# Rework of the SSD decay-matrix evaluation, the order of the attention output projection beside it, and the arenas that hold the SSD output halves

A Trainium2 kernel in Tile, reviewed for correctness before it was run.

## The reference

~~~python
import math
import jax, jax.numpy as jnp
from jax import lax
import numpy as np
D_MODEL = 1024
BATCH = 1
SEQ = 1024
DEPTH = 1
CHUNK = 64
Q_BLOCK = 128
EPS = 1e-6
ATTN_HEADS = 16
HEAD_DIM = 64
Q_RANK = 256
KV_RANK = 128
IDX_HEADS = 16
IDX_DIM = 64
TOPK_MAX = 256
NUM_BUCKETS = 32
MAX_DISTANCE = 128
D_INNER = 2 * D_MODEL
SSD_HEADDIM = 64
SSD_HEADS = D_INNER // SSD_HEADDIM
SSD_GROUPS = 8
D_STATE = 128
CONV_W = 4
CONV_DIM = D_INNER + 2 * SSD_GROUPS * D_STATE
D_FF = -(-8 * D_MODEL // (3 * 256)) * 256
IN_SIZES = [Q_RANK, KV_RANK, IDX_DIM, IDX_HEADS, D_INNER, CONV_DIM, SSD_HEADS, D_MODEL, D_MODEL]
IN_COLS = int(sum(IN_SIZES))
IN_SPLITS = [int(v) for v in np.cumsum(IN_SIZES)[:-1]]
kernel_name = "hybrid_dsa_ssd_gated_block"
def rmsnorm(x, w):
    x32 = x.astype(jnp.float32)
    y = x32 * lax.rsqrt(jnp.mean(x32 * x32, axis=-1, keepdims=True) + EPS)
    return (y * w.astype(jnp.float32)).astype(x.dtype)
def t5_bucket(rel):
    half = NUM_BUCKETS // 2
    max_exact = half // 2
    side = jnp.where(rel > 0, half, 0)
    n = jnp.abs(rel)
    large = max_exact + (jnp.log(jnp.maximum(n, max_exact).astype(jnp.float32) / max_exact)
                         / math.log(MAX_DISTANCE / max_exact) * (half - max_exact)).astype(jnp.int32)
    large = jnp.minimum(large, half - 1)
    return side + jnp.where(n < max_exact, n, large)
def sparse_mla_attention(q_lat, kv_lat, k_idx_raw, w_idx_raw, positions,
                         q_norm, kv_norm, w_uq, w_uv, w_qidx, kidx_norm, rel_bias):
    Bsz, L, _ = q_lat.shape
    nb = L // Q_BLOCK
    k_sel_n = min(TOPK_MAX, L // 4)
    qn = rmsnorm(q_lat, q_norm)
    q = (qn @ w_uq).reshape(Bsz, L, ATTN_HEADS, KV_RANK)
    q_idx = (qn @ w_qidx).reshape(Bsz, L, IDX_HEADS, IDX_DIM)
    kv = rmsnorm(kv_lat, kv_norm)
    k_idx = rmsnorm(k_idx_raw, kidx_norm)
    w_idx = w_idx_raw * (IDX_HEADS ** -0.5 * IDX_DIM ** -0.5)
    key_chunk = positions // CHUNK
    scale = KV_RANK ** -0.5
    def to_blocks(a):
        return jnp.moveaxis(a.reshape((Bsz, nb, Q_BLOCK) + a.shape[2:]), 1, 0)
    def block_fn(args):
        q_b, qi_b, w_b, pos_b = args
        q_chunk = pos_b // CHUNK
        rel = jax.nn.relu(jnp.einsum('bqhd,bsd->bqhs', qi_b, k_idx).astype(jnp.float32))
        iscore = jnp.einsum('bqh,bqhs->bqs', w_b.astype(jnp.float32), rel)
        admissible = key_chunk[:, None, :] <= q_chunk[:, :, None]
        iscore = jnp.where(admissible, iscore, -jnp.inf)
        _, idx = lax.top_k(iscore, k_sel_n)
        kv_sel = jax.vmap(lambda kv_b, i_b: kv_b[i_b])(kv, idx)
        pos_sel = jax.vmap(lambda p_b, i_b: p_b[i_b])(positions, idx)
        valid = (pos_sel // CHUNK) <= q_chunk[..., None]
        bias = rel_bias[t5_bucket(pos_sel - pos_b[..., None])]
        logits = jnp.einsum('bqhc,bqkc->bhqk', q_b, kv_sel).astype(jnp.float32) * scale
        logits = logits + jnp.transpose(bias, (0, 3, 1, 2)).astype(jnp.float32)
        logits = jnp.where(valid[:, None], logits, -jnp.inf)
        probs = jax.nn.softmax(logits, axis=-1).astype(kv_sel.dtype)
        return jnp.einsum('bhqk,bqkc->bqhc', probs, kv_sel)
    o = lax.map(block_fn, (to_blocks(q), to_blocks(q_idx), to_blocks(w_idx), to_blocks(positions)))
    o = jnp.moveaxis(o, 0, 1).reshape(Bsz, L, ATTN_HEADS, KV_RANK)
    o = jnp.einsum('blhc,hcd->blhd', o, w_uv)
    return o.reshape(Bsz, L, ATTN_HEADS * HEAD_DIM)
def ssd_mixer(z, xbc, dt_raw, conv_w, conv_b, dt_bias, a_log, d_skip, ssd_norm):
    Bsz, L, _ = xbc.shape
    nc = L // CHUNK
    R = SSD_HEADS // SSD_GROUPS
    xbc = lax.conv_general_dilated(xbc, conv_w[:, None, :], window_strides=(1,),
                                   padding=[(CONV_W - 1, 0)],
                                   dimension_numbers=('NWC', 'WIO', 'NWC'),
                                   feature_group_count=CONV_DIM) + conv_b
    xbc = jax.nn.silu(xbc)
    xs, Bm, Cm = jnp.split(xbc, [D_INNER, D_INNER + SSD_GROUPS * D_STATE], axis=-1)
    dt = jax.nn.softplus((dt_raw + dt_bias).astype(jnp.float32))
    A = -jnp.exp(a_log.astype(jnp.float32))
    xh = xs.reshape(Bsz, L, SSD_HEADS, SSD_HEADDIM)
    X = (xh * dt[..., None]).reshape(Bsz, nc, CHUNK, SSD_GROUPS, R, SSD_HEADDIM)
    Bc = Bm.reshape(Bsz, nc, CHUNK, SSD_GROUPS, D_STATE)
    Cc = Cm.reshape(Bsz, nc, CHUNK, SSD_GROUPS, D_STATE)
    dA = (dt * A).reshape(Bsz, nc, CHUNK, SSD_GROUPS, R).transpose(0, 1, 3, 4, 2)
    a_cum = jnp.cumsum(dA, axis=-1)
    causal = jnp.tril(jnp.ones((CHUNK, CHUNK), dtype=bool))
    seg = jnp.where(causal, a_cum[..., :, None] - a_cum[..., None, :], -jnp.inf)
    Lmat = jnp.exp(seg)
    CB = jnp.einsum('bclgn,bcsgn->bcgls', Cc, Bc)
    y_diag = jnp.einsum('bcgls,bcgrls,bcsgrp->bclgrp', CB, Lmat, X)
    decay = jnp.exp(a_cum[..., -1:] - a_cum)
    states = jnp.einsum('bclgn,bcgrl,bclgrp->bcgrpn', Bc, decay, X)
    chunk_decay = jnp.exp(a_cum[..., -1])
    def step(h, inp):
        s_c, d_c = inp
        return h * d_c[..., None, None] + s_c, h
    h0 = jnp.zeros_like(states[:, 0])
    _, prev = lax.scan(step, h0, (jnp.moveaxis(states, 1, 0), jnp.moveaxis(chunk_decay, 1, 0)))
    prev = jnp.moveaxis(prev, 0, 1)
    y_off = jnp.einsum('bclgn,bcgrpn,bcgrl->bclgrp', Cc, prev, jnp.exp(a_cum))
    y = (y_diag + y_off).reshape(Bsz, L, SSD_HEADS, SSD_HEADDIM) + d_skip[:, None] * xh
    y = y.reshape(Bsz, L, D_INNER)
    return rmsnorm(y * jax.nn.silu(z), ssd_norm)
def setup_inputs(seed: int = 0) -> dict:
    key = jax.random.key(seed)
    ks = jax.random.split(key, 32)
    nrm = lambda k, shape, s: jax.random.normal(k, shape, jnp.float32) * s
    gain = lambda k, n: 1.0 + 0.05 * jax.random.normal(k, (n,), jnp.float32)
    offset = jax.random.randint(ks[2], (BATCH, 1), 0, 16) * CHUNK
    positions = (offset + jnp.arange(SEQ, dtype=jnp.int32)[None, :]).astype(jnp.int32)
    dt0 = jnp.exp(jax.random.uniform(ks[20], (SSD_HEADS,), jnp.float32, math.log(1e-3), math.log(1e-1)))
    return {
        "x": nrm(ks[0], (BATCH, SEQ, D_MODEL), 1.0),
        "c": nrm(ks[1], (BATCH, D_MODEL), 1.0),
        "positions": positions,
        "ada_w": nrm(ks[3], (D_MODEL, 6 * D_MODEL), 0.5 * D_MODEL ** -0.5),
        "ada_b": nrm(ks[4], (6 * D_MODEL,), 0.02),
        "pre_norm_mix": gain(ks[5], D_MODEL),
        "post_norm_mix": gain(ks[6], D_MODEL),
        "pre_norm_ffn": gain(ks[7], D_MODEL),
        "post_norm_ffn": gain(ks[8], D_MODEL),
        "w_in": nrm(ks[9], (D_MODEL, IN_COLS), D_MODEL ** -0.5),
        "q_norm": gain(ks[10], Q_RANK),
        "kv_norm": gain(ks[11], KV_RANK),
        "w_uq": nrm(ks[12], (Q_RANK, ATTN_HEADS * KV_RANK), Q_RANK ** -0.5),
        "w_uv": nrm(ks[13], (ATTN_HEADS, KV_RANK, HEAD_DIM), KV_RANK ** -0.5),
        "rel_bias": nrm(ks[14], (NUM_BUCKETS, ATTN_HEADS), 0.3),
        "w_qidx": nrm(ks[15], (Q_RANK, IDX_HEADS * IDX_DIM), Q_RANK ** -0.5),
        "kidx_norm": gain(ks[16], IDX_DIM),
        "conv_w": nrm(ks[17], (CONV_W, CONV_DIM), CONV_W ** -0.5),
        "conv_b": nrm(ks[18], (CONV_DIM,), 0.02),
        "dt_bias": dt0 + jnp.log(-jnp.expm1(-dt0)),
        "a_log": jnp.log(jax.random.uniform(ks[21], (SSD_HEADS,), jnp.float32, 1.0, 16.0)),
        "d_skip": 1.0 + 0.1 * jax.random.normal(ks[22], (SSD_HEADS,), jnp.float32),
        "ssd_norm": gain(ks[23], D_INNER),
        "w_o_attn": nrm(ks[24], (ATTN_HEADS * HEAD_DIM, D_MODEL), (ATTN_HEADS * HEAD_DIM) ** -0.5),
        "w_o_ssd": nrm(ks[25], (D_INNER, D_MODEL), D_INNER ** -0.5),
        "w_out": nrm(ks[26], (D_MODEL, D_MODEL), D_MODEL ** -0.5),
        "w_ffn_in": nrm(ks[27], (D_MODEL, 2 * D_FF), D_MODEL ** -0.5),
        "w_ffn_out": nrm(ks[28], (D_FF, D_MODEL), D_FF ** -0.5),
    }
def reference(x, c, positions, ada_w, ada_b, pre_norm_mix, post_norm_mix, pre_norm_ffn,
              post_norm_ffn, w_in, q_norm, kv_norm, w_uq, w_uv, rel_bias, w_qidx, kidx_norm,
              conv_w, conv_b, dt_bias, a_log, d_skip, ssd_norm, w_o_attn, w_o_ssd, w_out,
              w_ffn_in, w_ffn_out):
    mod = (jax.nn.silu(c) @ ada_w + ada_b)[:, None, :]
    shift_m, scale_m, gate_m, shift_f, scale_f, gate_f = jnp.split(mod, 6, axis=-1)
    for _ in range(DEPTH):
        h = rmsnorm(x, pre_norm_mix) * (1.0 + scale_m) + shift_m
        proj = h @ w_in
        q_lat, kv_lat, k_idx, w_idx, z, xbc, dt_raw, g_a, g_b = jnp.split(proj, IN_SPLITS, axis=-1)
        y_a = sparse_mla_attention(q_lat, kv_lat, k_idx, w_idx, positions, q_norm, kv_norm,
                                   w_uq, w_uv, w_qidx, kidx_norm, rel_bias) @ w_o_attn
        y_b = ssd_mixer(z, xbc, dt_raw, conv_w, conv_b, dt_bias, a_log, d_skip, ssd_norm) @ w_o_ssd
        mix = (jax.nn.sigmoid(g_a) * y_a + jax.nn.sigmoid(g_b) * y_b) @ w_out
        x = x + gate_m * rmsnorm(mix, post_norm_mix)
        h2 = rmsnorm(x, pre_norm_ffn) * (1.0 + scale_f) + shift_f
        u_gate, u_up = jnp.split(h2 @ w_ffn_in, 2, axis=-1)
        f = (jax.nn.silu(u_gate) * u_up) @ w_ffn_out
        x = x + gate_f * rmsnorm(f, post_norm_ffn)
    return x
_drawn_inputs = setup_inputs
def setup_inputs(seed=0):
    import zlib
    import numpy as np
    out = dict(_drawn_inputs(seed))
    spreads = {}
    factors = {'post_norm_mix': 3.443,
     'pre_norm_ffn': 2.9,
     'post_norm_ffn': 4.255,
     'q_norm': 8.0,
     'kv_norm': 8.0,
     'rel_bias': 8.0,
     'w_qidx': 2.943,
     'kidx_norm': 8.0,
     'conv_b': 7.777,
     'd_skip': 4.653,
     'ssd_norm': 11.379}
    for name, (base, spread) in spreads.items():
        noise = np.random.default_rng([zlib.crc32(name.encode()), seed]).standard_normal(out[name].shape)
        drawn = base * np.exp(spread * noise) if base else spread * noise
        out[name] = __import__('jax').numpy.asarray(drawn.astype(out[name].dtype))
    for name, factor in factors.items():
        out[name] = (out[name] * factor).astype(out[name].dtype)
    return out
~~~

## The kernel before

This version passed the check below.

Parts that the change does not touch are left out, as marked.

~~~python
import math
from contextlib import ExitStack, contextmanager
from itertools import zip_longest
import numpy as np
import concourse.bass as bass
import concourse.tile as tile
from concourse import mybir
F32 = mybir.dt.float32
F32R = mybir.dt.float32r
BF = mybir.dt.bfloat16
AF = mybir.ActivationFunctionType
OP = mybir.AluOpType
AX = mybir.AxisListType
P = 128
D = 1024
L = 1024
KT = D // P
NT = L // P
EPS = 1e-6
Q_RANK, KV_RANK, HEADS, HD = 256, 128, 16, 64
TOPK = 256
D_INNER, SSD_HEADS, GROUPS = 2048, 32, 8
D_FF = 2816
FT = D_FF // P
NEG = -1e30
BIGGEST = float(np.finfo(np.float32).max)
LOWEST = -BIGGEST
QC = 256
ORDERED = (mybir.EngineType.PE, mybir.EngineType.Activation, mybir.EngineType.DVE)
FILL = "xxxxx" + "z" * 16 + "a" * 8 + "XXX"
HP_FIRST = 3
LEAD = 1.5
U_ORDER = (0, 2, 1, 3)
ATT_ORDER = ()
NCH = L // QC
LAST = ((0, 0, 512), (1, 0, 256), (1, 256, 256))
FFN_GROUPS = [4, 4, 4, 4, 3, 3]
EARLY = 18
COLS = {}
_n = 0
for _name, _w in (("ada_b", 48), ("pre_mix", 8), ("post_mix", 8), ("pre_ffn", 8), ("post_ffn", 8),
                  ("q_norm", 2), ("kv_norm", 1), ("kidx_norm", 1), ("conv_b", 32), ("cw0", 32),
                  ("cw1", 32), ("cw2", 32), ("cw3", 32), ("ssd_norm", 16), ("c", 8)):
    COLS[_name] = (_n, _w)
    _n += _w
NVEC = _n
TC = dict(schedule_with_timeline_sim=True)
class Arena:
    def __init__(self, ctx, tc, tag, slots, cols):
        self.pool = ctx.enter_context(tc.tile_pool(name="arena" + tag, bufs=slots))
        self.slots, self.tag, self.cols = slots, tag, cols
    def __call__(self, name, shape=None, dt=F32):
        return self.pool.tile(list(shape or (P, self.cols)), dt, name=name, tag=self.tag, bufs=self.slots)
def build(tc, a, dbg=None, stop=99, slots=None):
    nc = tc.nc
    V, S, G, T, SP = nc.vector, nc.scalar, nc.gpsimd, nc.tensor, nc.sync
    ctx = ExitStack()
    n_slots = dict(H=32, Q=26, R=8, EV=9, raw=4, hi=3, lo=3)
    n_slots.update(slots or {})
    con = ctx.enter_context(tc.tile_pool(name="con", bufs=1))
    sm = ctx.enter_context(tc.tile_pool(name="sm", bufs=2))
    wp = ctx.enter_context(tc.tile_pool(name="wp", bufs=2))
    vp = ctx.enter_context(tc.tile_pool(name="vp", bufs=1))
    H_ = Arena(ctx, tc, "H", n_slots["H"], 512)
    Q = Arena(ctx, tc, "Q", n_slots["Q"], 512)
    R = Arena(ctx, tc, "R", n_slots["R"], 1024)
    EV = Arena(ctx, tc, "EV", n_slots["EV"], 512)
    pd = ctx.enter_context(tc.tile_pool(name="pd", bufs=3, space=bass.MemoryType.PSUM))
    ps = ctx.enter_context(tc.tile_pool(name="ps", bufs=5, space=bass.MemoryType.PSUM))
    dr = ctx.enter_context(tc.tile_pool(name="dr", bufs=1, space=bass.MemoryType.DRAM))
    def bank_d(name):
        return pd.tile([P, 512], F32, name=name, tag="d", bufs=3)
    def bank(name):
        return ps.tile([P, 512], F32, name=name, tag="s", bufs=5)
    def f(x):
        return x.bitcast(F32)
    def half(b):
        return slice(512 * b, 512 * b + 512)
    BS = (0, 1)
    ALL = slice(0, 512)
# ... lines 81 to 86 left out
    def in_order(*engines):
        traced = nc.cur_bb.bb.instructions
        n = len(traced)
        last = traced[-1]
        yield
        n = next(k for k in reversed(range(len(traced))) if traced[k] is last) + 1
        prev = {}
        for i in traced[n:]:
            if i.engine in engines:
                if i.engine in prev:
                    tc.add_manual_dep(i, prev[i.engine], mybir.DependencyInfo(
                        mybir.DependencyClass.NoSync, mybir.DependencyReason.DATA), reason="in_order")
                prev[i.engine] = i.name
    barrier = {}
    def behind(ins):
        i = ins.ins
        if i.engine in barrier:
            tc.add_manual_dep(i, barrier[i.engine], mybir.DependencyInfo(
                mybir.DependencyClass.NoSync, mybir.DependencyReason.DATA), reason="behind")
    class Stream:
        def __init__(self, tag, width, raw_bufs, hi_bufs, lo_bufs, ahead):
            self.q, self.used, self.tiles, self.ahead = [], 0, [], ahead
            self.tag, self.width, self.bufs = tag, width, (raw_bufs, hi_bufs, lo_bufs)
        def plan(self, items):
            self.q.extend(items)
        def tile(self, part, dt):
            return wp.tile([P, self.width, P], dt, name=self.tag + "raw hi lo".split()[part],
                           tag=self.tag + str(part), bufs=self.bufs[part])
        def load(self):
            src, kt = self.q[len(self.tiles)]
            raw, hi, lo = self.tile(0, F32), self.tile(1, F32R), self.tile(2, F32R)
# ... lines 118 to 121 left out
        def next(self):
            self.used += 1
            while len(self.tiles) < min(self.used - 1 + self.ahead, len(self.q)):
                self.load()
            return self.tiles[self.used - 1]
    W = Stream("w", 4, n_slots["raw"], n_slots["hi"], n_slots["lo"], n_slots["hi"] - 1)
    def small_weights(src):
        raw, hi, lo = (wp.tile([P, 4, P], dt, name=tag, tag=tag, bufs=1)
                       for tag, dt in (("uraw", F32), ("uh", F32R), ("ul", F32R)))
        behind(SP.dma_start(raw, src))
        behind(S.activation(hi, raw, AF.Copy))
        behind(G.tensor_tensor(lo, raw, f(hi), op=OP.subtract))
        return hi, lo
    def col_tile(w):
        kt = w.shape[1]
        return [(w[:, k:k + min(4, kt - k)], min(4, kt - k)) for k in range(0, kt, 4)]
    vec = con.tile([P, NVEC], F32, name="vec")
    SP.dma_start(vec, a["vec"])
# ... lines 140 to 142 left out
    ident = con.tile([P, P], F32, name="ident")
    mask384 = con.tile([P, 384], F32, name="mask384")
    tri = mask384[:, 0:128]
    dtb = con.tile([P, 32], F32, name="dtb")
    alb = con.tile([P, 32], F32, name="alb")
    dsk = con.tile([P, 16], F32, name="dsk")
    ones = con.tile([P, P], F32, name="ones")
    V.memset(ones, 1.0)
    nhalf = con.tile([P, 8], F32, name="nhalf")
    V.memset(nhalf, -0.5)
    onec = ones[:, 0:1]
    dmask = con.tile([P, 2 * P], BF, name="dmask")
    V.memset(dmask, 0.0)
    V.memset(dmask[0:64, 192:256], NEG)
    d_sga = dr.tile([KT, P, L], F32, name="d_sga")
    d_gb = dr.tile([KT, P, L], F32, name="d_gb")
    d_att = dr.tile([KT, P, L], F32, name="d_att")
    d_ya = dr.tile([KT, P, L], F32, name="d_ya")
    d_z = dr.tile([16, P, L], F32, name="d_z")
    d_bc = dr.tile([GROUPS, 2, P, L], F32, name="d_bc")
    d_xs = dr.tile([16, P, L], F32, name="d_xs")
    d_y = dr.tile([16, P, L], F32, name="d_y")
    d_x1 = dr.tile([KT, P, L], F32, name="d_x1")
    d_a = dr.tile([FT, P, L], F32, name="d_a")
    d_p1 = dr.tile([EARLY, 2, P, 512], F32, name="d_p1")
    d_ac = dr.tile([NCH, SSD_HEADS, QC], F32, name="d_ac")
    d_ea = dr.tile([NCH, SSD_HEADS, QC], F32, name="d_ea")
    d_tbl = dr.tile([16, 384], F32, name="d_tbl")
    d_skew = dr.tile([16, P, 384], F32, name="d_skew")
    d_v = dr.tile([8, P, 8, P], F32, name="d_v")
    def dense(outs, pcs, xs):
        for pi, ((hi, lo), k0, ks) in enumerate(pcs):
            for o, b, sl in outs:
                for i, k in enumerate(ks):
                    for wt, xi in ((hi, 0), (hi, 1), (lo, 0)):
                        T.matmul(o, wt[:, k0 + i, :], xs[k][xi][b][:, sl],
                                 start=pi == 0 and i == 0 and wt is hi and xi == 0,
                                 stop=pi == len(pcs) - 1 and i == len(ks) - 1 and wt is lo)
    def dense_steps(o, b, w, xs, n=6):
        i = 0
        for (hi, lo), k0, ks in w:
            for j, k in enumerate(ks):
                for wt, xi in ((hi, 0), (hi, 1), (lo, 0)):
                    T.matmul(o, wt[:, k0 + j, :], xs[k][xi][b], start=i == 0, stop=i == 23)
                    i += 1
                    if i % n == 0 and i < 24:
                        yield
    def wpieces(ks, n=4):
        return [(W.next(), 0, ks[i:i + n]) for i in range(0, len(ks), n)]
    def split_to(src, hi, lo, lo_eng=None):
        S.activation(hi, src, AF.Copy)
        (lo_eng or V).tensor_tensor(lo, src, f(hi), op=OP.subtract)
    def split(alloc, src, name, shape=None, lo_eng=None):
        hi = alloc(name + "h", shape, F32R)
        lo = alloc(name + "l", shape, F32R)
        split_to(src, hi, lo, lo_eng)
        return hi, lo
    def rstd(sqs, n, rows=P, nt=4):
# ... lines 201 to 205 left out
        v = sm.tile([P, 8], F32, name="v")
        V.tensor_scalar(v[:, :nt], p8[:, :nt], 1.0 / n, EPS, op0=OP.mult, op1=OP.add)
        r = sm.tile([P, 8], F32, name="r")
# ... lines 209 to 217 left out
    cs = con.tile([P, 8], F32, name="cs")
    S.activation(cs, col("c", 0, 8), AF.Silu)
    mod = con.tile([P, 48], F32, name="mod")
    amul = con.tile([P, 8], F32, name="amul")
# ... lines 222 to 225 left out
    cs32 = sm.tile([P, 8, 32], F32, name="cs32", tag="r2", bufs=1)
    V.memset(cs32, 0.0)
    V.tensor_copy(cs32[:, :, 0:1], cs[:, :, None])
    def ada_mm(k, ts):
# ... lines 230 to 234 left out
        acc = sm.tile([P, 256], F32, name="adaacc", tag="rb", bufs=1)
# ... lines 236 to 243 left out
    def ada_slow(j):
        acc = sm.tile([P, P], F32, name="adas", bufs=4)
        ts = [wp.tile([P, 4, P], F32, name="adaw", tag="adaw", bufs=2) for h in range(2)]
# ... lines 247 to 252 left out
    AHEAD = 2
# ... lines 254 to 308 left out
    with in_order(*ORDERED):
# ... lines 310 to 349 left out
        nA = con.tile([P, 32], F32, name="nA")
        S.activation(nA, alb, AF.Exp)
    if stop <= 0:
        ctx.close()
        return
    ks8 = list(range(8))
    W.plan(col_tile(a["w_in"][0]))
    pmi = [bank_d("pmi"), bank("pmi")]
    dense([(pmi[b], b, ALL) for b in BS], wpieces(ks8), Hs)
    QN = [([None, None], [None, None]) for _ in range(2)]
    KS = ([None, None], [None, None])
# ... lines 361 to 368 left out
    for b in BS:
# ... lines 370 to 377 left out
        for t in range(2):
            V.scalar_tensor_tensor(raw[t], raw[t], col("q_norm", t), pr, op0=OP.mult, op1=OP.mult)
            QN[t][0][b], QN[t][1][b] = split(Q, raw[t], "qn", lo_eng=G)
            dump("qn", raw[t], (t, slice(None), half(b)))
    for b in BS:
        m, sq = misc[b], Q("sq")
# ... lines 384 to 386 left out
        V.scalar_tensor_tensor(kn[0:64], m[0:64], col("kidx_norm")[0:64], pr[0:64], op0=OP.mult, op1=OP.mult)
        hi, lo = Q("ksh", dt=F32R), Q("ksl", dt=F32R)
        for o in (0, 64):
            S.activation(hi[o:o + 64], kn[0:64], AF.Copy)
            V.tensor_tensor(lo[o:o + 64], kn[0:64], f(hi[0:64]), op=OP.subtract)
        KS[0][b], KS[1][b] = hi, lo
        dump("kn", kn[0:64], (slice(None), half(b)))
    widx = con.tile([P, NT, 16], F32, name="widx")
    dt = con.tile([P, NT, 32], F32, name="dt")
# ... lines 396 to 398 left out
    for b in BS:
# ... lines 400 to 403 left out
        V.tensor_scalar(widx[:, 4 * b:4 * b + 4], pt3[:, :, 96:112], 1.0 / 32.0, None, op0=OP.mult)
        V.tensor_tensor(xd[:, 4 * b:4 * b + 4], pt3[:, :, 64:96], dtb[:, None, :].to_broadcast([P, 4, 32]), op=OP.add)
    def dt_part():
        S.activation(e, xd, AF.Abs)
        S.activation(e, e, AF.Exp, scale=-1.0)
        V.tensor_scalar(q, e, 2.0, None, op0=OP.add)
        V.reciprocal(q, q)
# ... lines 411 to 416 left out
        V.tensor_scalar(pl, pl, 2.0, None, op0=OP.mult)
        V.scalar_tensor_tensor(dt, xd, 0.0, pl, op0=OP.max, op1=OP.add)
        V.scalar_tensor_tensor(dA, dt, -1.0, nA[:, None, :].to_broadcast([P, NT, 32]), op0=OP.mult, op1=OP.mult)
        pc = bank("pcum")
        pcv = pc[:, 0:256].rearrange("p (c t h) -> p c t h", c=NCH, t=2)
# ... lines 422 to 427 left out
        acum = con.tile([P, NT, 32], F32, name="acum")
        V.tensor_copy(acum.rearrange("p t h -> p (t h)"), pc[:, 0:256])
        tot = tmp[1][:, 1, 0:NCH, :]
        V.tensor_copy(tot.rearrange("p c h -> p (c h)"), ptot[:, 0:128])
        decay = con.tile([P, NT, 32], F32, name="decay")
        V.tensor_tensor(decay.rearrange("p (c t) h -> p c t h", t=2), tot[:, :, None, :].to_broadcast([P, NCH, 2, 32]),
                        acum.rearrange("p (c t) h -> p c t h", t=2), op=OP.subtract)
        S.activation(decay, decay, AF.Exp)
        cdec = con.tile([P, NCH, 32], F32, name="cdec")
        S.activation(cdec, tot, AF.Exp)
        acT = [R("acT") for b in BS]
        for b in BS:
            pa = bank("pacT")
            for t in range(4):
                T.transpose(pa[0:32, t * P:(t + 1) * P], acum[:, 4 * b + t, :], ident)
            for dst, fn in ((d_ac, AF.Copy), (d_ea, AF.Exp)):
                t = acT[b][0:32, 512 * (fn == AF.Exp):512 * (fn == AF.Exp) + 512]
                S.activation(t, pa[0:32], fn)
                SP.dma_start(dst[2 * b:2 * b + 2].rearrange("c h l -> h c l"), t.rearrange("h (c l) -> h c l", c=2))
        dump("dt", dt)
        dump("acum", acum)
        return acum, decay, cdec
    acum, decay, cdec = dt_part()
    bt = R("btmp", (P, 1024))
    onehot, rbias, rlast, tbl = bt[0:32, 0:384], bt[0:32, 384:400], bt[0:32, 400:416], bt[0:16, 512:896]
    S.dma_start(onehot, a["onehot"])
    S.dma_start(rbias, a["rel_bias"])
    S.dma_start(rlast, a["rel_bias"][15:16, :].to_broadcast([32, 16]))
    V.tensor_tensor(rbias, rbias, rlast, op=OP.subtract)
    pb = bank("ptbl")
    T.matmul(pb[0:16, 0:384], rbias, onehot, start=True, stop=True)
    S.activation(tbl, pb[0:16, 0:384], AF.Copy)
    SP.dma_start(d_tbl, tbl)
    SP.dma_start(d_skew, d_tbl[:, None, :].to_broadcast([16, P, 384]))
    if stop <= 1:
        ctx.close()
# ... lines 464 to 466 left out
    for c in range(8):
# ... lines 468 to 472 left out
        for hh in range(2):
            o, oo = 64 * hh, 64 - 64 * hh
            qs = []
            for b in BS:
                t = Q("qs", dt=F32R)
                cl = slice(256, 512) if b == 0 else ALL
                pv = pq[b][o:o + 64, cl]
# ... lines 480 to 483 left out
        for hh in range(2):
            qs = qss[hh]
            hd = 2 * c + hh
            for i in range(QT0, NT):
                n = (i + 1) * P
                st = qs[i // 4][:, (i % 4) * P:(i % 4 + 1) * P]
                rel = R("rel")
                for b in range(-(-n // 512)):
                    w_ = min(512, n - 512 * b)
                    pr = bank("prel")
                    for x in range(2):
                        T.matmul(pr[:, 0:max(w_, 256)], st, KS[x][b][:, 0:max(w_, 256)], start=x == 0, stop=x == 1)
                    S.activation(rel[:, 512 * b:512 * b + w_], pr[:, 0:w_], AF.Relu)
                ws = widx[:, i, hd:hd + 1]
                if hd == 0:
                    V.tensor_scalar(acc[i][:, 0:n], rel[:, 0:n], ws, None, op0=OP.mult)
                else:
                    V.scalar_tensor_tensor(acc[i][:, 0:n], rel[:, 0:n], ws, acc[i][:, 0:n], op0=OP.mult, op1=OP.add)
    KVT = (R("kvth", dt=F32R), R("kvtl", dt=F32R))
    for b in BS:
# ... lines 504 to 506 left out
        V.scalar_tensor_tensor(kv, kv, col("kv_norm"), pr, op0=OP.mult, op1=OP.mult)
        split_to(kv, KVT[0][:, half(b)], KVT[1][:, half(b)], lo_eng=G)
        dump("kv", kv, (slice(None), half(b)))
    for x in range(2):
        raw = Q("uvraw")
# ... lines 512 to 520 left out
    TINY = 2.0 ** -126
    class Ranked:
        def __init__(self, tiles, eng):
            self.tiles, self.eng = tiles, eng
            self.n = [(i + 1) * P for i in tiles]
            for name in ("c", "ce", "cand", "cnt", "kk", "ks", "sg", "tm"):
                setattr(self, name, sm.tile([P, len(tiles)], F32, name=name + "_", tag=name + eng, bufs=1))
# ... lines 528 to 531 left out
        def count(self, op, at, eng):
            for x, y in self.rows():
# ... lines 534 to 537 left out
                else:
                    S.activation(jk, y, AF.Sign, scale=-1.0, bias=a_, accum_out=o)
        def take(self, eng):
            self.count(OP.is_ge, self.cand, eng)
# ... lines 542 to 596 left out
    mkp = con.tile([P, 4224], BF, name="mk", tag="mk")
    MK = {}
# ... lines 599 to 619 left out
    def att_scores(u, uq, nb, out):
# ... lines 621 to 627 left out
        QQ = (qh, ql)
        rr = sm.tile([P, 4], F32, name="rr", bufs=4)
        out["rr"] = rr
        yield
        for t in range(2):
# ... lines 633 to 640 left out
            for hh in range(2):
# ... lines 642 to 648 left out
                mx = sm.tile([P, 4], F32, name="mx", bufs=6)
# ... lines 650 to 670 left out
    def att_out(hp, u, vt, PR):
        r2 = sm.tile([P, 2, 2, 64], F32, name="r2", bufs=1)
# ... lines 673 to 701 left out
        rb = sm.tile([P, 256], F32, name="rb", bufs=1)
# ... lines 703 to 705 left out
        yield
    def weave(x, nx, y, ny, z=iter(()), nz=0, lead=1):
        i = j = k = 0
        while i < nx or j < ny:
# ... lines 710 to 727 left out
    def attention(steps, last, beside=lambda: None):
        for s_ in steps + [None] * last:
            nxt = iter(())
            if s_ is not None:
                hp, u = s_
                if u == U_ORDER[0]:
                    vt = vp.tile([P, NT, P], F32, name="vt", bufs=1)
# ... lines 735 to 737 left out
                PR = {}
                nxt = att_scores(u, uq, nb, PR)
            prev = att.get("prev")
            if prev is None:
                weave(nxt, 5, iter(()), 0)
            else:
                weave(nxt, 5 if s_ else 0, att_out(*prev), 2 * prev[1] + 3, lead=LEAD)
            if s_ is not None:
                att["prev"] = (hp, u, vt, PR)
            beside()
    slow, late = iter(range(16, 48)), []
    def ada_next():
        j = next(slow, None)
# ... lines 751 to 758 left out
    if stop == 4:
        for k in range(KT):
            for b in BS:
                t = EV("attd")
                SP.dma_start(t, d_att[k][:, half(b)])
                dump("attn", t, (k, slice(None), half(b)))
        ctx.close()
        return
    def wide(c):
        W.plan(col_tile(a["w_in"][c]))
        p = [bank_d("pw") for b in BS]
        dense([(p[b], b, ALL) for b in BS], wpieces(ks8), Hs)
        return p
    def gate(c, dst, fn):
        p = wide(c)
        for b in BS:
            t = EV("g")
            S.activation(t, p[b], fn)
            SP.dma_start(dst[:, half(b)], t)
    def conv(ch, dst):
        p = wide(17 + ch)
        ts = [EV("cv") for b in BS]
        for b in BS:
            S.activation(ts[b], p[b], AF.Identity, bias=col("conv_b", ch), scale=col("cw3", ch))
        for s, nm_ in ((1, "cw2"), (2, "cw1"), (3, "cw0")):
            w = col(nm_, ch)
            V.scalar_tensor_tensor(ts[0][:, s:], p[0][:, :512 - s], w, ts[0][:, s:], op0=OP.mult, op1=OP.add)
            V.scalar_tensor_tensor(ts[1][:, :s], p[0][:, 512 - s:], w, ts[1][:, :s], op0=OP.mult, op1=OP.add)
            V.scalar_tensor_tensor(ts[1][:, s:], p[1][:, :512 - s], w, ts[1][:, s:], op0=OP.mult, op1=OP.add)
        return [(ts[b], dst[:, half(b)]) for b in BS]
    def conv_out(outs):
        for t, dst in outs:
            S.activation(t, t, AF.Silu)
            SP.dma_start(dst, t)
    def conv_group(g, n):
        tiles = ((16 + g, d_bc[g, 0]), (24 + g, d_bc[g, 1]), (2 * g, d_xs[2 * g]), (2 * g + 1, d_xs[2 * g + 1]))
        for i in range(0, 4, n):
# ... lines 796 to 799 left out
            else:
                conv_out(outs)
    n_x, n_z, n_a = iter(range(GROUPS)), iter(range(16)), iter(range(8))
    for kind in FILL:
        if kind in "xX":
# ... lines 805 to 816 left out
    state = con.tile([P, GROUPS, 256], F32, name="state", tag="mk")
    ysq = [Q("ysq") for b in BS]
    def ssd_in(c, g, out):
        hs = slice(4 * g, 4 * g + 4)
        cl = slice(QC * c, QC * c + QC)
        ld = R("ld", (P, 4, 256))
        bc, xs = ld[:, 0:2], ld[:, 2:4]
        SP.dma_start(bc, d_bc[g].rearrange("j p l -> p j l")[:, :, cl])
        SP.dma_start(xs, d_xs[2 * g:2 * g + 2].rearrange("j p l -> p j l")[:, :, cl])
        out["bc"], out["xs"] = bc, xs
        BT, CT = bc[:, 0], bc[:, 1]
        al = R("al", (P, 4, QC))
        SP.dma_start(al, d_ac[c, hs][None].to_broadcast([P, 4, QC]))
        late_ = Q("M")
        Mv = [al[:, 0:2], al[:, 2:4], late_.rearrange("p (h l) -> p h l", h=4)]
        for h in range(4):
            hd = 4 * g + h
            S.activation(Mv[2][:, h], al[:, h, 128:256], AF.Relu, scale=-1.0, bias=acum[:, 2 * c + 1, hd:hd + 1])
            S.activation(al[:, h], al[:, h], AF.Relu, scale=-1.0, bias=acum[:, 2 * c, hd:hd + 1])
        for m in (al, Mv[2]):
            S.activation(m, m, AF.Exp, scale=-1.0)
        yield
        pcb = bank("pcb")
        T.matmul(pcb[:, 0:256], BT[:, 0:128], CT, start=True, stop=True)
        T.matmul(pcb[:, 256:384], BT[:, 128:256], CT[:, 128:256], start=True, stop=True)
        cbm = Q("cbm", (P, 384))
        V.tensor_tensor(cbm, pcb[:, 0:384], mask384, op=OP.mult)
        for m, cb in ((al, cbm[:, 0:256]), (Mv[2], cbm[:, 256:384])):
            V.tensor_tensor(m, m, cb[:, None, :].to_broadcast(list(m.shape)), op=OP.mult)
        out["M"] = Mv
        yield
        px = bank("px")
        for t in range(2):
            for j in range(2):
                T.transpose(px[:, 256 * t + 128 * j:256 * t + 128 * j + 128], xs[:, j, P * t:P * t + P], ident)
        X = Q("X", (P, 2, 4, 64))
        V.tensor_tensor(X, px.rearrange("p (t h n) -> p t h n", t=2, h=4),
                        dt[:, 2 * c:2 * c + 2, hs, None].to_broadcast([P, 2, 4, 64]), op=OP.mult)
        out["X"] = X
        yield
        if c < NCH - 1:
            pbn = bank("pbn")
            for t in range(2):
                T.transpose(pbn[:, P * t:P * t + P], BT[:, P * t:P * t + P], ident)
            bn = Q("bn", (P, 2, P))
            S.activation(bn.rearrange("p t n -> p (t n)"), pbn[:, 0:256], AF.Copy)
            Xd = Q("Xd", (P, 2, 4, 64))
            G.tensor_tensor(Xd, X, decay[:, 2 * c:2 * c + 2, hs, None].to_broadcast([P, 2, 4, 64]), op=OP.mult)
            out["bn"], out["Xd"] = bn, Xd
        yield
    def ssd_out(c, g, z):
        hs = slice(4 * g, 4 * g + 4)
        cl = slice(QC * c, QC * c + QC)
        X, M, xs, CT = z["X"], z["M"], z["xs"], z["bc"][:, 1]
        st = state[:, g]
        zy = R("zy", (P, 4, 256))
        zc, yt = zy[:, 0:2], zy[:, 2:4]
        SP.dma_start(zc, d_z[2 * g:2 * g + 2].rearrange("j p l -> p j l")[:, :, cl])
        if c:
            for e in range(2):
                SP.dma_start(yt[64 * e:64 * e + 64],
                             d_ea[c, hs].rearrange("(j e) l -> e j l", e=2)[e:e + 1].to_broadcast([64, 2, QC]))
        pyd = bank("pyd")
        for j in range(2):
            for e in range(2):
                o = pyd[64 * e:64 * e + 64, 256 * j:256 * j + 256]
                T.matmul(o, X[:, 0, 2 * j + e], M[j][:, e], start=True, stop=False, skip_group_check=True)
                T.matmul(o[:, 128:256], X[:, 1, 2 * j + e], M[2][:, 2 * j + e], start=False, stop=True, skip_group_check=True)
            if j == 0:
                yield
        if c < NCH - 1:
            pst = bank("pst")
            for t in range(2):
                T.matmul(pst[:, 0:256], z["bn"][:, t], z["Xd"][:, t].rearrange("p h n -> p (h n)"), start=t == 0, stop=t == 1)
        yield
        if c:
            pyo = bank("pyo")
            for j in range(2):
                T.matmul(pyo[:, 256 * j:256 * j + 256], st[:, 128 * j:128 * j + 128], CT, start=True, stop=True)
            ytf = yt.rearrange("p j l -> p (j l)")
            V.tensor_tensor(ytf, ytf, pyo, op=OP.mult)
            V.tensor_tensor(ytf, ytf, pyd, op=OP.add)
        else:
            S.activation(yt.rearrange("p j l -> p (j l)"), pyd, AF.Copy)
        for j in range(2):
# ... lines 902 to 904 left out
        SP.dma_start(d_y[2 * g:2 * g + 2].rearrange("j p l -> p j l")[:, :, cl], yt)
        yield
        sq = Q("ysqt", (P, 2, 256))
        S.activation(sq, yt, AF.Square)
# ... lines 909 to 916 left out
        elif c < NCH - 1:
            G.tensor_tensor(st.rearrange("p (h n) -> p h n", h=4), st.rearrange("p (h n) -> p h n", h=4),
                            cdec[:, c, hs, None].to_broadcast([P, 4, 64]), op=OP.mult)
            V.tensor_tensor(st, st, pst[:, 0:256], op=OP.add)
        yield
    def beside():
        for t in range(8):
            W.plan(col_tile(a["w_in"][57 + t]))
            w = wpieces(ks8)
            for b in BS:
                p = bank_d("pw")
                yield from dense_steps(p, b, w, Hs)
                o = EV("g")
                S.activation(o, p, AF.Copy)
                SP.dma_start(d_gb[t][:, half(b)], o)
                yield
        AT = [([None, None], [None, None]) for _ in range(KT)]
        for b in BS:
            for k in range(KT):
                t = EV("atl")
                SP.dma_start(t, d_att[k][:, half(b)])
                AT[k][0][b], AT[k][1][b] = split(H_, t, "at", lo_eng=G if k % 2 else V)
        for t in range(8):
            W.plan(col_tile(a["w_o_attn"][t]))
            w = wpieces(ks8)
            for b in BS:
                ya = EV("ya")
                p = bank_d("poa")
                yield from dense_steps(p, b, w, AT)
                V.tensor_copy(ya, p)
                SP.dma_start(d_ya[t][:, half(b)], ya)
                yield
    filler = beside() if stop != 3 else iter(())
    if True:
        prev = None
        for s_ in [(c, g) for g in range(GROUPS) for c in range(NCH)] + [None]:
            z = {}
            weave(ssd_in(*s_, z) if s_ else iter(()), 4 if s_ else 0, ssd_out(*prev) if prev else iter(()), 4 if prev else 0, filler, 4)
            prev = s_ and (*s_, z)
        for _ in filler:
            pass
    if stop <= 3:
        for k in range(16):
            for b in BS:
                t = EV("ydump")
                SP.dma_start(t, d_y[k][:, half(b)])
                dump("y", t, (k, slice(None), half(b)))
        ctx.close()
        return
    gm = con.tile([P, 8], F32, name="gm")
    V.tensor_tensor(gm, mod[:, 16:24], col("post_mix", 0, 8), op=OP.mult)
    am2 = con.tile([P, 8], F32, name="am2")
    V.scalar_tensor_tensor(am2, mod[:, 32:40], 1.0, col("pre_ffn", 0, 8), op0=OP.add, op1=OP.mult)
    gf = con.tile([P, 8], F32, name="gf")
    V.tensor_tensor(gf, mod[:, 40:48], col("post_ffn", 0, 8), op=OP.mult)
    YB = [[None] * 16 for b in BS]
    def y_load(b, ks, places):
        for k in ks:
            t = EV("yl")
            SP.dma_start(t, d_y[k][:, half(b)])
            yh, yw = places("yh", dt=F32R), places("yw", dt=F32R)
            S.activation(yh, t, AF.Copy, scale=col("ssd_norm", k))
            V.scalar_tensor_tensor(yw, t, col("ssd_norm", k), f(yh), op0=OP.mult, op1=OP.subtract)
            YB[b][k] = ([yh] * 2, [yw] * 2)
    def merge(b, alloc):
        MG = []
        for t in range(8):
            W.plan(col_tile(a["w_o_ssd"][t]))
            p = bank_d("pos")
            dense([(p, b, ALL)], wpieces(list(range(16))), YB[b])
            m, ld = EV("mrg"), EV("sgb")
            SP.dma_start(ld, d_gb[t][:, half(b)])
            S.activation(ld, ld, AF.Sigmoid)
            V.tensor_tensor(m, p, rys[b], op=OP.mult)
            G.tensor_tensor(m, m, ld, op=OP.mult)
            ld, ga = EV("yal"), EV("sgal")
            SP.dma_start(ld, d_ya[t][:, half(b)])
            SP.dma_start(ga, d_sga[t][:, half(b)])
            S.activation(ga, ga, AF.Sigmoid)
            V.tensor_tensor(ld, ld, ga, op=OP.mult)
# ... lines 997 to 1007 left out
    def mixed(b, MG):
        mix, sacc = [], None
        for t in range(8):
            W.plan(col_tile(a["w_out"][t]))
        two = []
        for t in range(8):
            if b == 1 and t < 2:
                if t == 0:
                    for _ in range(2):
                        p, w = bank_d("pot"), wpieces(ks8)
                        dense_some(p, w, MG[:7], True, False)
                        two.append((p, w))
# ... lines 1020 to 1022 left out
            else:
                p = bank_d("pot")
                dense([(p, b, ALL)], wpieces(ks8), MG)
            mx_, sq = Q("mix"), Q("sqm")
            S.activation(mx_, p, AF.Copy)
# ... lines 1028 to 1033 left out
    def residual_steps(b, mix, sacc, x1):
        r = rstd([sacc], D)
        yield
        prm = rspread(r)
        sacc = None
        for t in range(8):
            xr = Q("xr")
            SP.dma_start(xr, a["xT"][t][:, half(b)])
            V.scalar_tensor_tensor(mix[t], mix[t], gm[:, t:t + 1], prm, op0=OP.mult, op1=OP.mult)
            (G if b and t % 2 == 0 else V).tensor_tensor(xr, mix[t], xr, op=OP.add)
# ... lines 1044 to 1048 left out
            x1.append(xr)
            SP.dma_start(d_x1[t][:, half(b)], xr)
        yield
        r = rstd([sacc], D)
        yield
        pr2 = rspread(r)
        for t in range(8):
            V.tensor_tensor(x1[t], x1[t], pr2, op=OP.mult)
        yield
    def ffn_input(b, x1):
        for t in range(8):
            h2 = x1[t]
            if b == 0:
                hi, lo = H_("h2h", dt=F32R), H_("h2l", dt=F32R)
                S.activation(hi, h2, AF.Identity, bias=mod[:, 24 + t:25 + t], scale=am2[:, t:t + 1])
            V.tensor_scalar(h2, h2, am2[:, t:t + 1], mod[:, 24 + t:25 + t], op0=OP.mult, op1=OP.add)
            if b == 0:
# ... lines 1066 to 1068 left out
    X = {n: [None] * 4 for n in ("11", "21", "22", "1", "2", "3", "4")}
    def ffn_sums(x, y):
        def parts(n, j, src, where, eng=V):
            X[n][j] = split(where, src, "x", lo_eng=eng)
        for j in range(4):
            b11, b21, b12, b22 = x[j], x[4 + j], y[j], y[4 + j]
            where = H_ if j < 2 else Q
            V.tensor_tensor(b11, b12, b11, op=OP.subtract)
            V.tensor_tensor(b12, b22, b12, op=OP.subtract)
            parts("22", j, b22, where, eng=G)
            V.tensor_tensor(b22, b22, b11, op=OP.subtract)
            V.tensor_tensor(b21, b21, b22, op=OP.subtract)
            parts("2", j, b22, where)
            parts("1", j, b11, where, eng=G)
            parts("3", j, b12, where)
            parts("4", j, b21, Q, eng=G)
    def in_r(name):
        t = R(name, (P, 2, 512), F32R)
        return t[:, 0], t[:, 1]
    y_load(0, range(16), H_)
    rys = []
    for b in BS:
        rys.append(wp.tile([P, 4, P], F32, name="rys", tag=("uraw", "uh")[b], bufs=1).rearrange("p k m -> p (k m)"))
        S.activation(rys[b], rbank(ysq[b], D_INNER), AF.Copy)
    MG = merge(0, in_r)
    y_load(1, range(16), H_)
    x1 = []
    for _ in residual_steps(0, *mixed(0, MG), x1):
        pass
    MG = merge(1, in_r)
    x1 = ffn_input(0, x1)
    def w_tile(part, name):
        return wp.tile([P, 4, P], F32, name=name, tag="w" + str(part), bufs=(n_slots["raw"], n_slots["hi"], n_slots["lo"])[part])
    def w_load(part, name, t, h):
        r = w_tile(part, name)
        SP.dma_start(r, a["w_ffn_in"][t][:, 4 * h:4 * h + 4])
        return r
    def w_parts(src):
        w = R("wr", (P, 2, 4, P), F32R)
        S.activation(w[:, 0], src, AF.Copy)
        G.tensor_tensor(w[:, 1], src, f(w[:, 0]), op=OP.subtract)
# ... lines 1110 to 1115 left out
    def first_two(a11, a12):
        p = bank("p0")
        product(p, w_parts(a11), "11", True)
        p1 = EV("p1")
        S.activation(p1, p, AF.Copy)
        p2 = bank_d("p2")
        product(p2, w_parts(a12), "21", True)
        return p, p1, p2
    def early(ts):
        for t in ts:
            w = [w_parts(w_load(0, "a1", t, h)) for h in BS]
            p, p1 = bank("p0"), EV("p1")
            product(p, w[0], "11", True)
            S.activation(p1, p, AF.Copy)
            SP.dma_start(d_p1[t, 0], p1)
            yield
            p2, g = bank_d("p2"), EV("g0")
            product(p2, w[1], "21", True)
            V.tensor_tensor(g, p2, p1, op=OP.add)
            S.activation(g, g, AF.Silu)
            SP.dma_start(d_p1[t, 1], g)
            yield
    def gate_up(t):
        a11, a12 = w_load(0, "a11", t, 0), w_load(0, "a12", t, 1)
        a21, a22 = w_load(1, "a21", FT + t, 0), w_load(1, "a22", FT + t, 1)
        if t < EARLY:
            p, p1, g0 = bank("p0"), EV("p1"), EV("g0")
            SP.dma_start(p1, d_p1[t, 0])
            SP.dma_start(g0, d_p1[t, 1])
# ... lines 1145 to 1152 left out
        product(p, w_parts(s2), "2", p1 is not None)
        g1 = EV("g1")
        if p1 is None:
            S.activation(g1, p, AF.Copy)
# ... lines 1157 to 1159 left out
        product(p5, w_parts(s1), "1", True)
        u1 = EV("u1")
        if p1 is None:
            S.activation(u1, p5, AF.Copy)
# ... lines 1164 to 1172 left out
        V.tensor_tensor(g1, g1, u1, op=OP.mult)
        SP.dma_start(d_a[t][:, half(1)], g1)
        product(p, w_parts(a22), "4", False)
        if p1 is None:
            V.tensor_tensor(g0, p, g0, op=OP.mult)
        else:
            V.tensor_tensor(p1, p, p1, op=OP.add)
            V.tensor_tensor(g0, g0, p1, op=OP.mult)
        SP.dma_start(d_a[t][:, half(0)], g0)
    with in_order(mybir.EngineType.PE):
        mix, sacc = mixed(1, MG)
# ... lines 1184 to 1197 left out
    NG = len(FFN_GROUPS)
    for gi, gn in enumerate(FFN_GROUPS):
        AH = [([None, None], [None, None]) for _ in range(gn)]
        for t in range(gn):
            for b in BS:
                r = EV("al")
                SP.dma_start(r, d_a[f0 + t][:, half(b)])
                AH[t][0][b], AH[t][1][b] = split(Q if gi % 2 else H_, r, "a")
# ... lines 1206 to 1219 left out
        else:
            fo = []
            for t in range(8):
                raw = W.tile(0, F32)
# ... lines 1224 to 1314 left out
def kernel(**inputs):
# ... lines 1316 to 1319 left out
    a = {n: nc.dram_tensor(n, v.shape, mybir.dt.from_np(v.dtype), kind="ExternalInput").ap() for n, v in arrays.items()}
    a["out"] = nc.dram_tensor("out", (KT, P, L), F32, kind="ExternalOutput").ap()
# ... lines 1322 to 1327 left out
~~~

## The change

The decay factors of the SSD scan were built with a ScalarE Relu pass followed by an Exp pass. Keeping the cumulative sum negated lets one Exp with a bias produce them, and the clamp to 1 moves into the VectorE multiply that already applies the masked CB product. The last three column tiles of the attention output projection run one sequence half at a time so that half of the attention operand is released early. Six of the sixteen SSD output tiles of the first half go to the Q arena, so loading of the second half can start sooner.

~~~diff
--- before.py
+++ after.py
@@ -35,8 +35,10 @@
 NCH = L // QC
 LAST = ((0, 0, 512), (1, 0, 256), (1, 256, 256))
 FFN_GROUPS = [4, 4, 4, 4, 3, 3]
 EARLY = 18
+POA_BOTH = 5
+Y_IN_Q = range(8, 14)
 COLS = {}
 _n = 0
 for _name, _w in (("ada_b", 48), ("pre_mix", 8), ("post_mix", 8), ("pre_ffn", 8), ("post_ffn", 8),
                   ("q_norm", 2), ("kv_norm", 1), ("kidx_norm", 1), ("conv_b", 32), ("cw0", 32),
@@ -443,8 +445,9 @@
             for dst, fn in ((d_ac, AF.Copy), (d_ea, AF.Exp)):
                 t = acT[b][0:32, 512 * (fn == AF.Exp):512 * (fn == AF.Exp) + 512]
                 S.activation(t, pa[0:32], fn)
                 SP.dma_start(dst[2 * b:2 * b + 2].rearrange("c h l -> h c l"), t.rearrange("h (c l) -> h c l", c=2))
+        V.tensor_scalar(acum, acum, -1.0, None, op0=OP.mult)
         dump("dt", dt)
         dump("acum", acum)
         return acum, decay, cdec
     acum, decay, cdec = dt_part()
@@ -830,20 +833,18 @@
         late_ = Q("M")
         Mv = [al[:, 0:2], al[:, 2:4], late_.rearrange("p (h l) -> p h l", h=4)]
         for h in range(4):
             hd = 4 * g + h
-            S.activation(Mv[2][:, h], al[:, h, 128:256], AF.Relu, scale=-1.0, bias=acum[:, 2 * c + 1, hd:hd + 1])
-            S.activation(al[:, h], al[:, h], AF.Relu, scale=-1.0, bias=acum[:, 2 * c, hd:hd + 1])
-        for m in (al, Mv[2]):
-            S.activation(m, m, AF.Exp, scale=-1.0)
+            S.activation(Mv[2][:, h], al[:, h, 128:256], AF.Exp, bias=acum[:, 2 * c + 1, hd:hd + 1])
+            S.activation(al[:, h], al[:, h], AF.Exp, bias=acum[:, 2 * c, hd:hd + 1])
         yield
         pcb = bank("pcb")
         T.matmul(pcb[:, 0:256], BT[:, 0:128], CT, start=True, stop=True)
         T.matmul(pcb[:, 256:384], BT[:, 128:256], CT[:, 128:256], start=True, stop=True)
         cbm = Q("cbm", (P, 384))
         V.tensor_tensor(cbm, pcb[:, 0:384], mask384, op=OP.mult)
         for m, cb in ((al, cbm[:, 0:256]), (Mv[2], cbm[:, 256:384])):
-            V.tensor_tensor(m, m, cb[:, None, :].to_broadcast(list(m.shape)), op=OP.mult)
+            V.scalar_tensor_tensor(m, m, 1.0, cb[:, None, :].to_broadcast(list(m.shape)), op0=OP.min, op1=OP.mult)
         out["M"] = Mv
         yield
         px = bank("px")
         for t in range(2):
@@ -881,10 +882,8 @@
             for e in range(2):
                 o = pyd[64 * e:64 * e + 64, 256 * j:256 * j + 256]
                 T.matmul(o, X[:, 0, 2 * j + e], M[j][:, e], start=True, stop=False, skip_group_check=True)
                 T.matmul(o[:, 128:256], X[:, 1, 2 * j + e], M[2][:, 2 * j + e], start=False, stop=True, skip_group_check=True)
-            if j == 0:
-                yield
         if c < NCH - 1:
             pst = bank("pst")
             for t in range(2):
                 T.matmul(pst[:, 0:256], z["bn"][:, t], z["Xd"][:, t].rearrange("p h n -> p (h n)"), start=t == 0, stop=t == 1)
@@ -935,24 +934,25 @@
             for k in range(KT):
                 t = EV("atl")
                 SP.dma_start(t, d_att[k][:, half(b)])
                 AT[k][0][b], AT[k][1][b] = split(H_, t, "at", lo_eng=G if k % 2 else V)
-        for t in range(8):
-            W.plan(col_tile(a["w_o_attn"][t]))
-            w = wpieces(ks8)
-            for b in BS:
-                ya = EV("ya")
-                p = bank_d("poa")
-                yield from dense_steps(p, b, w, AT)
-                V.tensor_copy(ya, p)
-                SP.dma_start(d_ya[t][:, half(b)], ya)
-                yield
+        for ts, bs in [((t,), BS) for t in range(POA_BOTH)] + [(range(POA_BOTH, 8), (b,)) for b in BS]:
+            for t in ts:
+                W.plan(col_tile(a["w_o_attn"][t]))
+                w = wpieces(ks8)
+                for b in bs:
+                    ya = EV("ya")
+                    p = bank_d("poa")
+                    yield from dense_steps(p, b, w, AT)
+                    V.tensor_copy(ya, p)
+                    SP.dma_start(d_ya[t][:, half(b)], ya)
+                    yield
     filler = beside() if stop != 3 else iter(())
     if True:
         prev = None
         for s_ in [(c, g) for g in range(GROUPS) for c in range(NCH)] + [None]:
             z = {}
-            weave(ssd_in(*s_, z) if s_ else iter(()), 4 if s_ else 0, ssd_out(*prev) if prev else iter(()), 4 if prev else 0, filler, 4)
+            weave(ssd_in(*s_, z) if s_ else iter(()), 4 if s_ else 0, ssd_out(*prev) if prev else iter(()), 3 if prev else 0, filler, 4)
             prev = s_ and (*s_, z)
         for _ in filler:
             pass
     if stop <= 3:
@@ -973,9 +973,10 @@
     def y_load(b, ks, places):
         for k in ks:
             t = EV("yl")
             SP.dma_start(t, d_y[k][:, half(b)])
-            yh, yw = places("yh", dt=F32R), places("yw", dt=F32R)
+            where = places(k)
+            yh, yw = where("yh", dt=F32R), where("yw", dt=F32R)
             S.activation(yh, t, AF.Copy, scale=col("ssd_norm", k))
             V.scalar_tensor_tensor(yw, t, col("ssd_norm", k), f(yh), op0=OP.mult, op1=OP.subtract)
             YB[b][k] = ([yh] * 2, [yw] * 2)
     def merge(b, alloc):
@@ -1084,15 +1085,15 @@
             parts("4", j, b21, Q, eng=G)
     def in_r(name):
         t = R(name, (P, 2, 512), F32R)
         return t[:, 0], t[:, 1]
-    y_load(0, range(16), H_)
+    y_load(0, range(16), lambda k: Q if k in Y_IN_Q else H_)
     rys = []
     for b in BS:
         rys.append(wp.tile([P, 4, P], F32, name="rys", tag=("uraw", "uh")[b], bufs=1).rearrange("p k m -> p (k m)"))
         S.activation(rys[b], rbank(ysq[b], D_INNER), AF.Copy)
     MG = merge(0, in_r)
-    y_load(1, range(16), H_)
+    y_load(1, range(16), lambda k: H_)
     x1 = []
     for _ in residual_steps(0, *mixed(0, MG), x1):
         pass
     MG = merge(1, in_r)
~~~

## The check

The check is the build for the chip, then a run in the instruction-level simulator with its race detector on. The run must end, and the outputs must be finite and agree with the reference within bounds. The ways it can end:

A. it passes
B. a data race: two accesses to the same memory (SBUF, PSUM or DRAM) that nothing orders, a PSUM bank conflict among them
C. a semaphore race: a wait that different increments can meet, or an increment or clear that is not ordered with a wait and can change what the wait sees
D. deadlock or hang: instructions wait on each other for ever, whether the build finds the cycle, the simulator stops, or the run times out
E. NaN or inf turns up in an output or on the way
F. wrong values: finite, but they differ from the reference by more than the check allows
G. a read of memory that was never written or still holds another tile's data, or an access out of bounds
H. the build refuses the kernel: no space, an operand or instruction that the hardware rules do not allow, or a check of the builder such as low-precision accumulation
I. the chip stops the program with an error

## The review, before the run

**Decay matrix, algebra.** Before, the code computed exp(-relu(acum_s - al)), which is exp(min(al - acum_s, 0)). Now `acum` holds -acum_s, and `AF.Exp, bias=acum[...]` gives exp(al - acum_s). The later `op0=OP.min` with 1.0 gives the same value, because exp is monotone.

`Mv[2][:, h]` reads `al[:, h, 128:256]` before `al[:, h]` is overwritten in place, and each `h` touches only its own slice. `cb[:, None, :].to_broadcast` keeps the shapes it had. Immediate scalars in `scalar_tensor_tensor` are already used elsewhere.

**Negation of `acum`.** `V.tensor_scalar(acum, acum, -1.0, ...)` is traced after the `decay` subtraction and after the transposes that feed `d_ac` and `d_ea`. The DRAM copies and `decay` therefore keep the old sign. Tile orders the overwrite behind the PE reads, and the ScalarE bias reads behind the overwrite. `cdec` comes from `tot`. The shown later uses of `acum` are the two biases. The changed `dump` is debug only.

**Overflow.** This place deserves the least trust. The Relu used to keep the exponent at or below 0. Now anti-causal entries reach Exp with a positive argument spanning up to 127 steps, in both the 0..127 block and the 128..255 block.
- Each step contributes dt·|A|, with |A| up to 16 and mean dt about 1.5·dt0, dt0 up to 0.1.
- Exp overflows past about 88.7, which is 0.70 per step, so a head with |A|·dt0 above about 0.46 overflows.
- By the draws of `a_log` and `dt_bias`, about four of the 32 heads should do so. Inf in `al` and `Mv[2]` is nearly certain.

The next reader is `V.scalar_tensor_tensor(m, m, 1.0, cb..., op0=OP.min, op1=OP.mult)`. It gives min(inf, 1) = 1, then 1·0 = 0 where `cbm` is masked. Without the min, inf·0 would be NaN. No other instruction reads the unclamped tile, since the `pyd` matmuls read it afterwards. Exp has no NaN input, as `al` and `acum` are finite. The output is therefore finite. What stays open is whether the simulator objects to a transient inf.

**Attention projection.** The list covers t = 0..4 with both halves, then t = 5..7 with b = 0, then t = 5..7 with b = 1: all 16 pairs, once each. Every `W.plan(col_tile(...))` adds two pieces and every `wpieces(ks8)` takes two, so the stream stays aligned although three weights load twice. Each pair still yields 3 + 1 times, so the filler keeps 64 + 64 = 128 steps against 33·4 = 132.

**`ssd_out` steps.** Dropping the yield at `j == 0` leaves three, matching `3 if prev else 0`. Live "s" banks are `pyd`, `pst`, `pyo`, plus `pcb`, `px` or `pbn`, each of which has its evacuation traced in its own step. Five banks suffice. The accumulation order within each `pyd` region is unchanged.

**Arenas.** `y_load(0)` takes 20 H tiles and 12 Q tiles.
- Q has 26 slots. `ysq` holds 2 and two SSD steps hold about 12. The 12 new tiles come later in Q's write order, so they can only wait for SSD tiles, which do not wait for them.
- The next Q users, `mix`, `sqm` and `xr`, come after `merge(0)`, the last reader of the 12.
- H has 32 slots. `y_load(1)` takes 12 free ones and waits on `merge(0)` for 20. `merge(0)` asks for no H slot. `ffn_input` wants H only after `merge(1)`.
- EV keeps code order, so waiting `yl` tiles cannot overtake the tiles of `merge(0)`.

Both arenas give `(P, 512)` F32R tiles, so dtype and space do not change.

**Others.** No manual semaphore is added, and DRAM tiles remain tracked by Tile. Exp precision is the same, and the diagonal is exactly exp(0).

Chances: A 0.62, B 0.02, C 0.01, D 0.05, E 0.22, F 0.03, G 0.02, H 0.02, I 0.01.

Forecast: A

## The result

The version produced NaN or inf.

~~~text
NonfiniteError: dt.float32@al_11707_set+640:[[1024, 128], [1, 128]]_acted has 349 nonfinite elements, 2.130126953125%
~~~

## The repair

A later version passed the same check. Against the failing version:

~~~diff
--- before.py
+++ after.py
@@ -440,19 +440,18 @@
         acT = [R("acT") for b in BS]
         for b in BS:
             pa = bank("pacT")
             for t in range(4):
                 T.transpose(pa[0:32, t * P:(t + 1) * P], acum[:, 4 * b + t, :], ident)
             for dst, fn in ((d_ac, AF.Copy), (d_ea, AF.Exp)):
                 t = acT[b][0:32, 512 * (fn == AF.Exp):512 * (fn == AF.Exp) + 512]
                 S.activation(t, pa[0:32], fn)
                 SP.dma_start(dst[2 * b:2 * b + 2].rearrange("c h l -> h c l"), t.rearrange("h (c l) -> h c l", c=2))
-        V.tensor_scalar(acum, acum, -1.0, None, op0=OP.mult)
         dump("dt", dt)
         dump("acum", acum)
         return acum, decay, cdec
     acum, decay, cdec = dt_part()
     bt = R("btmp", (P, 1024))
     onehot, rbias, rlast, tbl = bt[0:32, 0:384], bt[0:32, 384:400], bt[0:32, 400:416], bt[0:16, 512:896]
     S.dma_start(onehot, a["onehot"])
     S.dma_start(rbias, a["rel_bias"])
     S.dma_start(rlast, a["rel_bias"][15:16, :].to_broadcast([32, 16]))
@@ -828,28 +827,30 @@
         SP.dma_start(xs, d_xs[2 * g:2 * g + 2].rearrange("j p l -> p j l")[:, :, cl])
         out["bc"], out["xs"] = bc, xs
         BT, CT = bc[:, 0], bc[:, 1]
         al = R("al", (P, 4, QC))
         SP.dma_start(al, d_ac[c, hs][None].to_broadcast([P, 4, QC]))
         late_ = Q("M")
         Mv = [al[:, 0:2], al[:, 2:4], late_.rearrange("p (h l) -> p h l", h=4)]
         for h in range(4):
             hd = 4 * g + h
-            S.activation(Mv[2][:, h], al[:, h, 128:256], AF.Exp, bias=acum[:, 2 * c + 1, hd:hd + 1])
-            S.activation(al[:, h], al[:, h], AF.Exp, bias=acum[:, 2 * c, hd:hd + 1])
+            S.activation(Mv[2][:, h], al[:, h, 128:256], AF.Relu, scale=-1.0, bias=acum[:, 2 * c + 1, hd:hd + 1])
+            S.activation(al[:, h], al[:, h], AF.Relu, scale=-1.0, bias=acum[:, 2 * c, hd:hd + 1])
+        for m in (al, Mv[2]):
+            S.activation(m, m, AF.Exp, scale=-1.0)
         yield
         pcb = bank("pcb")
         T.matmul(pcb[:, 0:256], BT[:, 0:128], CT, start=True, stop=True)
         T.matmul(pcb[:, 256:384], BT[:, 128:256], CT[:, 128:256], start=True, stop=True)
         cbm = Q("cbm", (P, 384))
         V.tensor_tensor(cbm, pcb[:, 0:384], mask384, op=OP.mult)
         for m, cb in ((al, cbm[:, 0:256]), (Mv[2], cbm[:, 256:384])):
-            V.scalar_tensor_tensor(m, m, 1.0, cb[:, None, :].to_broadcast(list(m.shape)), op0=OP.min, op1=OP.mult)
+            V.tensor_tensor(m, m, cb[:, None, :].to_broadcast(list(m.shape)), op=OP.mult)
         out["M"] = Mv
         yield
         px = bank("px")
         for t in range(2):
             for j in range(2):
                 T.transpose(px[:, 256 * t + 128 * j:256 * t + 128 * j + 128], xs[:, j, P * t:P * t + P], ident)
         X = Q("X", (P, 2, 4, 64))
         V.tensor_tensor(X, px.rearrange("p (t h n) -> p t h n", t=2, h=4),
                         dt[:, 2 * c:2 * c + 2, hs, None].to_broadcast([P, 2, 4, 64]), op=OP.mult)
~~~

## Which parts matter

Each of these was run through the same check:

- only the part of the repair at lines 449 to 449 (from `V.tensor_scalar(acum, acum, -1.0, None, op0=OP.mult)`) of the failing version: gave wrong values ("output 0 (1, 1024, 1024): relative error 1.621e-01 (under 2e-2 is asked for); farthest at (0, 488, 359): -4.0086750984191895 for 2.6976685523986816")
- only the part of the repair at lines 837 to 838 (from `S.activation(Mv[2][:, h], al[:, h, 128:256], AF.Exp, bias=acum[:, 2 * `) of the failing version: gave wrong values ("output 0 (1, 1024, 1024): relative error 1.621e-01 (under 2e-2 is asked for); farthest at (0, 488, 359): -4.0086750984191895 for 2.6976685523986816")
- only the part of the repair at lines 846 to 846 (from `V.scalar_tensor_tensor(m, m, 1.0, cb[:, None, :].to_broadcast(list(m.s`) of the failing version: produced NaN or inf, as before
- the repair without its part at lines 449 to 449 (from `V.tensor_scalar(acum, acum, -1.0, None, op0=OP.mult)`) of the failing version: gave wrong values ("output 0 (1, 1024, 1024): relative error 1.621e-01 (under 2e-2 is asked for); farthest at (0, 488, 359): -4.0086750984191895 for 2.6976685523986816")
- the repair without its part at lines 837 to 838 (from `S.activation(Mv[2][:, h], al[:, h, 128:256], AF.Exp, bias=acum[:, 2 * `) of the failing version: gave wrong values ("output 0 (1, 1024, 1024): relative error 1.621e-01 (under 2e-2 is asked for); farthest at (0, 488, 359): -4.0086750984191895 for 2.6976685523986816")
- the repair without its part at lines 846 to 846 (from `V.scalar_tensor_tensor(m, m, 1.0, cb[:, None, :].to_broadcast(list(m.s`) of the failing version: passed the check

## Why

The fault is in the two lines that feed an unclamped argument to Exp:

`S.activation(Mv[2][:, h], al[:, h, 128:256], AF.Exp, bias=acum[:, 2 * c + 1, hd:hd + 1])`
`S.activation(al[:, h], al[:, h], AF.Exp, bias=acum[:, 2 * c, hd:hd + 1])`

**What is computed.** `dA` is the negative of dt times exp(a_log), so its running sum falls along the sequence. `al` holds that sum for the target position l. After the new negation, `acum` holds its negative for the source position s. The argument is therefore sum(l) − sum(s). It is at most 0 for l ≥ s and positive for l < s. The tile holds both sides, because the causal mask is applied later through `cbm`.

**Which access the message names.** `al` is a `(P, 4, QC)` tile, so a partition row has 4·256 = 1024 elements, which matches the step 1024. Offset 640 is 2·256 + 128, and 128 elements follow. That is `al[:, 2, 128:256]`, the input of the first line above in the trip h = 2 of the loop over heads. Which group and chunk it was is not settled.

**The size.** 349 of 128·128 = 16384 elements is 2.130126953125 %. fp32 Exp overflows above about 88.7. The farthest anti-causal pairs form a triangular corner, and a corner of 26 diagonals holds 26·27/2 = 351 elements, at distances 102 to 127. That fits a decay of about 0.87 per step. This is an inference from the count, not something printed.

**Why the clamp did not help.** `op0=OP.min` stands in the later VectorE instruction. The activated values were already nonfinite when the checker saw them, so the clamp could not prevent the report. The old Relu clamped the argument before Exp, so every factor lay between 0 and 1.

**The repair.** Restoring Relu and then `S.activation(m, m, AF.Exp, scale=-1.0)` keeps the argument at or below 0, so the overflow is never formed. That removes the nonfinite value itself rather than hiding it. Removing the negation belongs with it, because Relu with `scale=-1.0` needs the positive-sign bias to give sum(s) − sum(l). The repair without the line-846 part passed, so these two parts together are enough for this check.

Either part alone gives wrong values, with the same error of 1.621e-01. The reason is common. Without the negation, Exp gives exp(sum(l) + sum(s)). With the negation and Relu, the result is exp(−relu(−sum(l) − sum(s))), which is the same number since both sums are at most 0. It is finite, but the two sums are added where they should be subtracted. The two four-way counterparts (the repair without line 449, and without lines 837–838) reduce to that same expression.

The line-846 part is not needed for the pass. Restoring the plain multiply alone leaves the same failure, and leaving the min in place does no harm, because a factor already at most 1 is unchanged.

The attention projection order, the removed yield and the Q/H placement stay in the passing version and have nothing to do with the failure.

**Not settled.** No run shows the failing arithmetic with the intermediate check absent. Whether its final output would have been right is therefore not run.

## On a chip

Nothing shown proves harm on a chip: if Exp saturates to inf or a large number and VectorE's min returns 1, the masked product is 0 and the result would be right. The ScalarE skill page gives +Inf for an Exp input of +Inf, but for a finite argument above 88.7 it says no more than that exp overflows far positive, and no page states what min does with inf. The failure itself is the simulator's objection to the intermediate; the chip outcome is not run.

## The review in hindsight

The review named the cause and chose another letter. It put the overflow at arguments above 88.7, worked out 0.70 per step over 127 steps, and wrote "Inf in `al` and `Mv[2]` is nearly certain." The report is exactly that: 349 nonfinite values in the activation from `al[:, 2, 128:256]`.

The step that went wrong is the weight given to "What stays open is whether the simulator objects to a transient inf." The question was not open: the list of endings has under E "NaN or inf turns up in an output or on the way". The review followed the inf to its consumer, found that min(inf, 1)·0 gives 0, and judged finiteness there. It then gave A 0.62 and E 0.22, although it had no line or page showing that an intermediate inf is tolerated. Once the inf was called nearly certain, the forecast rested wholly on that question.

The two Exp lines, with the draws of `a_log` and `dt_bias`, were enough to see before any run that the inf is written as an instruction's own output, ahead of the clamp. The version that passed clamped the argument before Exp, so moving the clamp past Exp took away the one thing that kept this intermediate finite. The code alone does not show the checker's rule, but the printed list of endings does.

The account of the step counts, the projection order and the arenas agrees with the later passing version, which kept those changes. The algebra and the sign change hold on reading, but no passing run tests them, because the repair took both out. The estimate of about four overflowing heads is not tested by any run.

## What to carry to other kernels

When a clamp is moved from before a transcendental to after it, bound the argument over every element the instruction touches, masked ones included, and not only over the elements that survive the mask. A finite final result does not clear the change: this check also fails on nonfinite values on the way to the output. When a sign convention is changed together with the operation that uses it, the two must be reverted together, since either part alone gave wrong values here.
